# A change to a kernel

A Trainium2 kernel in Tile. Each change is traced through the code before it is run; then its result is given, and at the end why.

## The inputs

From the reference program:

~~~python
D_MODEL = 1024
BATCH = 1
SEQ = 1024
DEPTH = 1
FOX_HEAD_DIM = 64
FOX_HEADS = (D_MODEL // 2) // FOX_HEAD_DIM
FOX_WIDTH = FOX_HEADS * FOX_HEAD_DIM
RET_HEAD_DIM = 128
RET_HEADS = (D_MODEL - FOX_WIDTH) // RET_HEAD_DIM
RET_WIDTH = RET_HEADS * RET_HEAD_DIM
MIX_WIDTH = FOX_WIDTH + RET_WIDTH
D_FF = 256 * int(math.ceil(8 * D_MODEL / 3 / 256))
CONV_WIDTH = 3
Q_BLOCK = 128
RET_CHUNK = 128
ROPE_BASE = 10000.0
LN_EPS = 1e-5
GN_EPS = 1e-6
ALPHA = (2 * DEPTH) ** 0.25
BETA = (8 * DEPTH) ** -0.25
IN_SIZES = [FOX_WIDTH, FOX_WIDTH, FOX_WIDTH, FOX_HEADS,
            RET_WIDTH, RET_WIDTH, RET_WIDTH, RET_WIDTH]
IN_COLS = sum(IN_SIZES)
IN_SPLITS = [int(v) for v in np.cumsum(IN_SIZES)[:-1]]
kernel_name = "fox_retnet_hymba_deepnorm_adaln_layer"
_drawn_inputs = setup_inputs
def setup_inputs(seed: int = 0) -> dict:
    key = jax.random.key(seed)
    ks = jax.random.split(key, 16)
    f32 = jnp.float32
    x = jax.random.normal(ks[0], (BATCH, SEQ, D_MODEL), f32)
    c = jax.random.normal(ks[1], (BATCH, D_MODEL), f32)
    w_ada = jax.random.normal(ks[2], (DEPTH, D_MODEL, 6 * D_MODEL), f32) * D_MODEL ** -0.5
    b_ada = 0.01 * jax.random.normal(ks[3], (DEPTH, 6 * D_MODEL), f32)
    col_scale = np.ones((IN_COLS,), np.float32)
    fv0 = 2 * FOX_WIDTH
    col_scale[fv0:fv0 + FOX_WIDTH] = BETA
    rv0 = 3 * FOX_WIDTH + FOX_HEADS + 2 * RET_WIDTH
    col_scale[rv0:rv0 + RET_WIDTH] = BETA
    w_in = (jax.random.normal(ks[4], (DEPTH, D_MODEL, IN_COLS), f32)
            * D_MODEL ** -0.5 * jnp.asarray(col_scale))
    b_f = 2.0 + 0.1 * jax.random.normal(ks[5], (DEPTH, FOX_HEADS), f32)
    w_out = jax.random.normal(ks[6], (DEPTH, MIX_WIDTH, D_MODEL), f32) * MIX_WIDTH ** -0.5 * BETA
    ln1_g = 1.0 + 0.02 * jax.random.normal(ks[7], (DEPTH, D_MODEL), f32)
    ln1_b = 0.02 * jax.random.normal(ks[8], (DEPTH, D_MODEL), f32)
    w_up = jax.random.normal(ks[9], (DEPTH, D_MODEL, 2 * D_FF), f32) * D_MODEL ** -0.5 * BETA
    conv_w = jax.random.normal(ks[10], (DEPTH, CONV_WIDTH, 2 * D_FF), f32) * CONV_WIDTH ** -0.5
    conv_b = 0.02 * jax.random.normal(ks[11], (DEPTH, 2 * D_FF), f32)
    w_down = jax.random.normal(ks[12], (DEPTH, D_FF, D_MODEL), f32) * D_FF ** -0.5 * BETA
    ln2_g = 1.0 + 0.02 * jax.random.normal(ks[13], (DEPTH, D_MODEL), f32)
    ln2_b = 0.02 * jax.random.normal(ks[14], (DEPTH, D_MODEL), f32)
    return {"x": x, "c": c, "w_ada": w_ada, "b_ada": b_ada, "w_in": w_in,
            "b_f": b_f, "w_out": w_out, "ln1_g": ln1_g, "ln1_b": ln1_b,
            "w_up": w_up, "conv_w": conv_w, "conv_b": conv_b, "w_down": w_down,
            "ln2_g": ln2_g, "ln2_b": ln2_b}
def setup_inputs(seed=0):
    import zlib
    import numpy as np
    out = dict(_drawn_inputs(seed))
    spreads = {}
    factors = {'b_ada': 8.0,
     'b_f': 64.0,
     'ln1_g': 7.872,
     'ln1_b': 8.283,
     'conv_b': 8.0,
     'ln2_g': 7.517,
     'ln2_b': 7.871}
    for name, (base, spread) in spreads.items():
        noise = np.random.default_rng([zlib.crc32(name.encode()), seed]).standard_normal(out[name].shape)
        drawn = base * np.exp(spread * noise) if base else spread * noise
        out[name] = __import__('jax').numpy.asarray(drawn.astype(out[name].dtype))
    for name, factor in factors.items():
        out[name] = (out[name] * factor).astype(out[name].dtype)
    return out
~~~

## The kernel

This version passes the check below. Parts that the changes do not touch are left out, as marked.

~~~python
from contextlib import ExitStack
import concourse.bass as bass
import concourse.tile as tile
from concourse import mybir
from concourse.masks import make_identity
from concourse._compat import with_exitstack
F32 = mybir.dt.float32
F32R = mybir.dt.float32r
BF16 = mybir.dt.bfloat16
I32 = mybir.dt.int32
AF = mybir.ActivationFunctionType
ALU = mybir.AluOpType
P = 128
S = 1024
D = 1024
NT = S // P
ND = D // P
FH = 8
RH = 4
DFF = 2816
NFF = DFF // P
ALPHA = 2.0 ** 0.25
LN_EPS = 1e-5
# ... lines 24 to 32 stand in the diff
    tc: tile.TileContext,
    x: bass.AP,
    xT: bass.AP,
    cT: bass.AP,
    ada1: bass.AP,
    ada2: bass.AP,
    b_cols: bass.AP,
    w_ret: bass.AP,
# ... lines 41 to 55 left out
):
    nc = tc.nc
    PS = bass.MemoryType.PSUM
    gp = ctx.enter_context(tc.tile_pool(name="gp", bufs=1))
    cp = ctx.enter_context(tc.tile_pool(name="cp", bufs=1))
    sp = ctx.enter_context(tc.tile_pool(name="sp", bufs=1))
    dp = ctx.enter_context(tc.tile_pool(name="dp", bufs=1, space=bass.MemoryType.DRAM))
    NB = {"H": 16, "VM": 10, "R": 4, "X": 18, "S": 3, "T": 4}
    def slot(tag, shape, dtype, name, padded=None):
        return gp.tile(shape, dtype, tag=tag, bufs=NB[tag], name=name, padded_shape=padded)
# ... lines 66 to 72 stand in the diff
    make_identity(nc, ident)
    identb = cp.tile([P, P], BF16, tag="identb", name="identb")
    nc.vector.tensor_copy(identb, ident)
    epsc = cp.tile([P, 1], F32, tag="epsc", name="epsc")
    nc.vector.memset(epsc, LN_EPS)
    ones = cp.tile([P, P], F32, tag="ones", name="ones")
    nc.vector.memset(ones, 1.0)
    maskb = cp.tile([P, P], BF16, tag="maskb", name="maskb")
# ... lines 81 to 85 left out
    tri = cp.tile([P, P], F32, tag="tri", name="tri")
# ... lines 87 to 93 left out
    bcol = cp.tile([P, 6, ND], F32, tag="bcol", name="bcol")
    nc.sync.dma_start(bcol, b_cols)
    cse = small([P, ND], "cse")
    nc.scalar.activation(cse, cs, AF.Exp, scale=-1.0)
# ... lines 98 to 117 left out
        for _ in range(3):
            root_step(y, t, w, n, nc.vector.tensor_scalar, nc.vector.tensor_tensor)
    ps = ctx.enter_context(tc.tile_pool(name="ps", bufs=1, space=PS))
    def bank2(name):
        return ps.tile([P, 1024], F32, tag="A", bufs=2, name=name)
    def bank(name):
        return ps.tile([P, 512], F32, tag="B", bufs=4, name=name)
    def bcast_rows(src, n):
        return bass.AP(tensor=src.tensor, offset=src.offset, ap=[[0, P], [1, n]])
    order = {}
    def queued(key, fn, *args, **kw):
        if key in order:
            with tc.issue_after(order[key].ins):
                order[key] = fn(*args, **kw)
        else:
            order[key] = fn(*args, **kw)
    gates = dp.tile([2, D], F32, tag="gates", name="gates")
    gcol = cp.tile([P, 2, ND], F32, tag="gcol", name="gcol")
    csb = slot("VM", [P, D], F32, "csb")
    def row_sum(a, sl, out, first, by=None):
# ... lines 138 to 147 stand in the diff
        mm(pt, ahi, wlo, start=False, stop=False)
        mm(pt, alo, whi, start=False, stop=stop)
    def in_turn(*args, **kw):
        queued("PE", nc.tensor.matmul, *args, **kw)
    def vec(fn, **kw):
        return queued("DVE", fn, **kw)
    def vec_scalar(**kw):
        vec(nc.vector.tensor_scalar, **kw)
    def vec_tensor(**kw):
        vec(nc.vector.tensor_tensor, **kw)
    def turn(*args):
        queued("PE", nc.tensor.transpose, *args)
    blk = tc.block(name='r', schedule_with_timeline_sim=True)
    blk.__enter__()
    csp = [bank2(f"csp{q}")[:, :512] for q in range(2)]
    fa = [bank2(f"fa{i}") for i in range(2)]
    first = [fa[0][:, :512], fa[0][:, 512:], fa[1][:, :512], fa[1][:, 512:]]
    first += [bank(f"fb{i}") for i in range(3)]
    w0 = []
    mod1 = cp.tile([P, ND, 2], F32, tag="mod1", name="mod1")
# ... lines 168 to 174 stand in the diff
        queued("SP", nc.sync.dma_start, bfb, bcast_rows(b_f, FH))
        wgr = tmp([P, 512], F32, "wgr")
        queued("SP", nc.sync.dma_start, wgr[:, 0:64].rearrange("p (j h) -> p j h", h=FH), w_g)
        w1_load(3)
        lnc = cp.tile([P, 2, ND], F32, tag="lnc", name="lnc")
        queued("SP", nc.sync.dma_start, lnc, ln1_cols)
        cw = cp.tile([P, 2 * NFF, 4], F32, tag="cw", name="cw")
        return rc, bfb, wgr, lnc, cw
    def h_cuts(j):
        return [slice(0, 512), slice(512, S)] if j == 0 else [slice(0, S)]
    xts = []
    def h_load(j):
        if j >= ND:
            return
        a = [slot("VM", [P, D], F32, f"ada1_{j}_{k}") for k in range(2)]
        for k in range(2):
            queued("SP", nc.sync.dma_start, a[k], ada1[j, k])
        raw = slot("R", [P, 512], F32, f"wrr0_{j}")
# ... lines 193 to 212 left out
    def h_low(j):
        raw, w = hs[j][1], w0[j]
        queued("DVE", nc.vector.tensor_tensor,
               out=w[:, 1, :], in0=raw, in1=f(w[:, 0, :]), op=ALU.subtract)
    def h_mod(j):
        xt = hs[j][2]
        hi = slot("H", [P, S], F32R, f"hhi{j}")
        sc, sh = mod1[:, j, 0:1], mod1[:, j, 1:2]
        for sl in h_cuts(j):
            queued("ACT", nc.scalar.activation, hi[:, sl], xt[:, sl], AF.Identity,
                   scale=sc, bias=sh)
        queued("ACT", nc.scalar.activation, xt, xt, AF.Identity, scale=sc, bias=sh)
        hhi.append(hi)
    def h_lo(j):
        lo = slot("H", [P, S], F32R, f"hlo{j}")
# ... lines 228 to 233 left out
        for _ in range(n):
# ... lines 235 to 269 left out
    def w1_low(k):
        w, raw = w1[k]
        queued("DVE", nc.vector.tensor_tensor, out=w[:, 1, :], in0=raw, in1=f(w[:, 0, :]),
               op=ALU.subtract)
    for j in range(ND):
# ... lines 275 to 292 left out
        if j + 3 == ND:
            rc, bfb, wgr, lnc, cw = ret_consts()
        if j + 1 == ND:
# ... lines 296 to 300 left out
            w1 = [w for w, _ in w1]
        hi, lo = hhi[j], hlo[j]
        for t in range(3):
            for b, c in enumerate(CO):
                in_turn(first[b], (hi, hi, lo)[t][:, c * P:(c + 1) * P],
                        w0[j][:, (0, 1, 0)[t], :],
                        start=(j == 0 and t == 0), stop=(j == ND - 1 and t == 2))
    rv_d = dp.tile([NT, P, 512], F32, tag="rv_d", name="rv_d")
    V2d = dp.tile([FH, P, NT, P], F32, tag="V2d", name="V2d")
    h12d = dp.tile([2, 4, P, 512], F32, tag="h12d", name="h12d")
    mixR = dp.tile([RH, P, S], F32, tag="mixR", name="mixR")
    def row_proj(c, ws, part, pt):
        if part == 0:
            pt = bank(f"rp{c}") if c % 2 else bank2(f"rp{c}")[:, :512]
        for j in (2 * part, 2 * part + 1):
            three(pt, hhi[j][:, c * P:(c + 1) * P], hlo[j][:, c * P:(c + 1) * P],
# ... lines 317 to 332 stand in the diff
        nc.sync.dma_start(rv_d[c], t)
    def half_tiles(key):
        hop[key] = [[slot("X", [P, 2, 512], F32R, f"r{key}_{u}_{c}") for c in range(2)]
                    for u in range(2)]
    hop = {}
    def t_part(key, j, src):
        hi, lo = (hop[key][u][j // 2][:, j % 2, :] for u in range(2))
        nc.scalar.copy(hi, src)
        vec(nc.vector.tensor_tensor, out=lo, in0=src, in1=f(hi), op=ALU.subtract)
    def t_sums(j):
        if j % 2 == 0:
            for key in ("t2", "t3", "t4"):
                if j == 0:
                    hop[key] = [[], []]
                for u in range(2):
# ... lines 348 to 355 stand in the diff
            op0=ALU.mult, op1=ALU.subtract)
        t_part("t2", j, o2)
        t_part("t3", j, o1)
        t_part("t4", j, e2)
    def t_first(j):
        e1 = xts[j][:, 0:512]
        hi, lo = hhi[j][:, 512:S], hlo[j][:, 512:S]
        nc.scalar.copy(hi, e1)
        vec(nc.vector.tensor_tensor, out=lo, in0=e1, in1=f(hi), op=ALU.subtract)
    def h12_save(j):
        for u, t in enumerate((hhi[j], hlo[j])):
            nc.sync.dma_start(h12d[u, j], f(t[:, 512:S]))
# ... lines 368 to 394 stand in the diff
            in1=f(w[:, :, 0, :]), op=ALU.subtract)
        return w.rearrange("p j u h -> p j (u h)")
    L = cp.tile([P, NT, FH], F32, tag="L", name="L")
    cum_d = dp.tile([64, P], F32, tag="cum_d", name="cum_d")
    def forget_proj(n, wg):
        sl = slice(n * 512, n * 512 + 512)
        pt = bank(f"pf{n}")
        for j in range(ND):
            in_turn(pt[:2 * FH], wg[:, j, :], hhi[j][:, sl], start=(j == 0), stop=False,
                    skip_group_check=True)
            in_turn(pt[:FH], wg[:, j, 0:FH], hlo[j][:, sl], start=False, stop=(j == ND - 1),
                    skip_group_check=True)
        t = tmp([2 * FH, 512], F32, f"fT{n}")
        nc.scalar.copy(t, pt[:2 * FH])
        return t
    def forget_rows(n, t, pt):
        for i in range(4):
            c = 4 * n + i
            turn(pt[:, c * 2 * FH:(c + 1) * 2 * FH], t[:, i * P:(i + 1) * P],
                 ident[:2 * FH, :2 * FH])
    def forget_out(pt):
        src = pt[:, 0:2 * FH * NT].rearrange("p (c u h) -> p c u h", u=2, h=FH)
# ... lines 417 to 466 stand in the diff
            return h_[j][:, 0:512] if g == 1 else h_[j][:, 512:S]
        if g in (2, 3):
            return h_[j + 4][:, 0:512] if g == 2 else h_[j + 4][:, 512:S]
        return hop[{6: "t2", 7: "t3", 4: "t4"}[g]][u][j // 2][:, j % 2, :]
    def r_prod(p, g, half, pt, start, stop):
        whi, wlo = W["r", p, g]
        for j in (2 * half, 2 * half + 1):
            bh, bl = r_moving(g, 0, j), r_moving(g, 1, j)
            a, b = start and j == 0, stop and j == 3
            in_turn(pt, whi[:, j, :], bh, start=a, stop=False, skip_group_check=True)
            in_turn(pt, whi[:, j, :], bl, start=False, stop=False, skip_group_check=True)
            in_turn(pt, wlo[:, j, :], bh, start=False, stop=b, skip_group_check=True)
    sts, todo = [{} for _ in range(RH)], {}
    def at(t, fn, *args):
        todo.setdefault(t, []).append((fn, args))
    def emit(t):
        for fn, args in sorted(todo.pop(t, []), key=lambda e: RANK.index(e[0])):
            fn(*args)
    def spin(x, n):
        sl = slice(n * 512, n * 512 + 512)
# ... lines 487 to 498 stand in the diff
        t = tmp([P, 512], F32, f"th{len(spins)}")
        nc.scalar.activation(t, x[:, n * 512:n * 512 + 512], AF.Tanh, scale=0.5 * sign)
        spins[id(x), n] = t
    def swish_end(x, n):
        sl = slice(n * 512, n * 512 + 512)
        vec(nc.vector.scalar_tensor_tensor, out=x[:, sl], in0=spins[id(x), n], scalar=1.0,
            in1=x[:, sl], op0=ALU.add, op1=ALU.mult)
    def r_begin(h):
# ... lines 507 to 517 stand in the diff
        pa = bank(f"pa{h}_{c}")
        in_turn(pa[:, 0:128], k, q, start=True, stop=True)
        if c < NT - 1:
            turn(pa[:, 128:256], k, ident)
        sT = sp.tile([P, P], F32, tag="sT", bufs=3, name=f"sT{h}_{c}")
        vec(nc.vector.tensor_tensor, out=sT, in0=pa[:, 0:128], in1=st["dec"], op=ALU.mult)
# ... lines 524 to 543 stand in the diff
        po = bank(f"po{h}_{c}")
        in_turn(po[:, 0:128], st.pop(("sT", c)), st["v"][:, c, :], start=True, stop=(c == 0))
        if c > 0:
            in_turn(po[:, 0:128], st["q"][:, c * P:c * P + P], st["R"][c - 1],
# ... lines 548 to 562 stand in the diff
            root_step(*st["root"], NT, vec_scalar, vec_tensor)
            return
# ... lines 565 to 617 stand in the diff
            if k == 0 and part == 1:
                pf = bank("pfT")
# ... lines 620 to 634 stand in the diff
        e = lt("le")
        nc.scalar.activation(e, L, AF.Abs)
        nc.scalar.activation(e, e, AF.Exp, scale=-1.0)
# ... lines 638 to 679 left out
    def fox_w(h):
        raw = slot("R", [P, ND, P], F32, f"wqkr{h}")
# ... lines 682 to 698 left out
    def fox_proj(h, w, T, t, part, mm=nc.tensor.matmul):
# ... lines 700 to 702 left out
        if part == 0:
            T["pt"] = bank(f"qk{h}_{t}")
        pt = T["pt"]
        for j in (2 * part, 2 * part + 1):
# ... lines 707 to 709 left out
        if part == 3:
            nc.scalar.activation(qh[:64, sl], pt[:64], AF.Copy, scale=-0.125)
            nc.scalar.copy(ks[:64, sl], pt[64:])
            nc.vector.scalar_tensor_tensor(
                out=ql[:64, sl], in0=pt[:64], scalar=-0.125, in1=f(qh[:64, sl]),
                op0=ALU.mult, op1=ALU.subtract,
            )
            nc.vector.tensor_tensor(
                out=ks[64:, sl], in0=pt[64:], in1=f(ks[:64, sl]), op=ALU.subtract
# ... lines 719 to 739 stand in the diff
        x = up_[p][u]
        sts[h][kind] = x
        if kind == "g":
            swish(x, n, -1.0 if u else 1.0)
            at(tick + 2, swish_end, x, n)
        else:
            spin(x, n)
            at(tick + 3, spin_end, x, n)
    up_ = {}
    def r_evac(p, g, st, tick):
        X, YZ = st["X"], st["YZ"]
        lo_, hi_ = slice(0, 512), slice(512, S)
        if g in (1, 6, 5):
            t = tmp([P, 512], F32, f"r{g}_{p}")
# ... lines 754 to 762 left out
        elif g == 3:
            vec(nc.vector.tensor_tensor, out=up_[p][0][:, hi_], in0=YZ[:, hi_], in1=st[6], op=ALU.add)
            u_out(p, 0, 1, tick)
        else:
            nc.scalar.copy(up_[p][1][:, lo_], X)
            u_out(p, 1, 0, tick)
    for p in range(NP):
        st = {"X": bank(f"rX{p}"), "YZ": bank2(f"rY{p}")}
        for gi, g in enumerate(GROUPS):
            pt = {2: st["YZ"][:, 0:512], 5: st["YZ"][:, 512:S], 3: st["YZ"][:, 512:S]}.get(g, st["X"])
            for half in range(2):
                tick = 14 * p + 2 * gi + half
                emit(tick)
                r_prod(p, g, half, pt, g in (1, 2, 5), g in (2, 3, 4))
# ... lines 777 to 802 stand in the diff
                for j in range(4):
                    h12_load(j)
            if (p, gi) == (NP - 1, 5):
# ... lines 806 to 808 left out
    for h in range(FH):
        V2.append(slot("VM", [P, NT, P], F32R, f"V2_{h}"))
        nc.gpsimd.dma_start(V2[h], V2d[h])
    tick = 14 * NP
    for t in range(2):
# ... lines 814 to 825 stand in the diff
        span = (i + 1) * P
        tag = "S" if i % 2 == 0 else "R" if h < FH - 1 else "VM"
        Ssb = slot(tag, [P, S], F32, f"S{h}_{i}")
        cuts = [(0, min(max(span, 256), 512))]
        if span > 512:
            cuts.append((512, max(span, 768)))
        mn = small([P, 1], f"mn{h}_{i}")
        qs = slice(i * P, (i + 1) * P)
        pt = bank2(f"ps{h}_{i}")
# ... lines 835 to 859 left out
    def fox_turn(h, i, Ssb):
# ... lines 861 to 868 left out
        for t in range((i + 4) // 4):
# ... lines 870 to 876 left out
            src = pt[:, :n * P].rearrange("p (k q) -> p k q", q=P)
# ... lines 878 to 881 left out
    def fox_pv(h, g):
# ... lines 883 to 893 left out
        dst = mixF[h // 4, g // 2][a:a + 64, (h // 2) % 2, (g % 2) * 256:(g % 2) * 256 + 256]
        nc.scalar.copy(dst, pv[b:b + 64, :256])
        nc.vector.tensor_tensor(out=dst, in0=pv[a:a + 64, :256], in1=dst, op=ALU.add)
    AB = cp.tile([P, 2, ND], F32, tag="AB", name="AB")
# ... lines 898 to 908 left out
    def cols_lo(key, c, src, sl):
        hi, lo = hop[key][0][c][:, :, sl], hop[key][1][c][:, :, sl]
# ... lines 911 to 923 left out
        pt = bank(f"nT{i}_{q}")
# ... lines 925 to 929 left out
    def h2_out(i, q, pt):
        n, q0 = i % 2, (i // 2) * P
        for b in range(4):
            j = 4 * q + b
            nc.scalar.activation(
                hr[j // 2, n][:, j % 2, q0:q0 + P], pt[:, b * P:(b + 1) * P], AF.Identity,
                scale=AB[:, 0, j:j + 1], bias=AB[:, 1, j:j + 1],
# ... lines 937 to 954 left out
    def h2_sum1(c, sl):
        e1, o1, e2, o2 = h2_part(c, sl)
        nc.vector.tensor_tensor(out=e1, in0=e1, in1=o1, op=ALU.subtract)
    def h2_sum3(c, sl):
        e1, o1, e2, o2 = h2_part(c, sl)
        nc.vector.scalar_tensor_tensor(out=o1, in0=o1, scalar=-1.0, in1=o2, op0=ALU.mult, op1=ALU.add)
    def h2_sum2(c, sl):
        e1, o1, e2, o2 = h2_part(c, sl)
        nc.vector.scalar_tensor_tensor(out=o2, in0=e1, scalar=-1.0, in1=o2, op0=ALU.mult, op1=ALU.subtract)
    def h2_sum4(c, sl):
        e1, o1, e2, o2 = h2_part(c, sl)
# ... lines 966 to 993 left out
    def park_high(k):
        hi, raw = park[k]
        nc.scalar.copy(hi.bitcast(F32R), raw)
    def park_low(k):
        if k in park:
            hi, raw = park[k]
# ... lines 1000 to 1013 left out
    def x_load(i):
        acc = slot("VM", [P, D], F32, f"acc{i}")
# ... lines 1016 to 1027 left out
    def op_split(i, m4):
        half, q0 = i // 4, (i % 4) * P
        s_ = slot("R", [P, 2, 4, P], F32R, f"mxs{i}_{m4}")
        for k in range(2):
            if m4 == 0:
                src = mixF[k, half][:, :, q0:q0 + P]
            else:
                src = rows_[i][:, 256 * k:256 * k + 256].rearrange("p (h s) -> p h s", h=2)
# ... lines 1036 to 1059 left out
    def op_sum(i, n):
        acc, t_ = accs[i], sos[i][:, 512:1024]
# ... lines 1062 to 1067 left out
    def op_mean(i):
# ... lines 1069 to 1074 left out
        nc.scalar.activation(r, r, AF.Sqrt, scale=1.0 / D, bias=epsc)
    def op_norm(i):
        acc, r, nmu = accs[i], osum[i, "r"], osum[i, "nmu"]
        nc.vector.reciprocal(r, r)
        pins["bias"] = nc.vector.tensor_tensor(out=nmu, in0=nmu, in1=r, op=ALU.mult)
        pins["norm"] = nc.scalar.activation(acc, acc, AF.Identity, scale=r, bias=nmu)
        nc.sync.dma_start(x1d[i], acc)
# ... lines 1082 to 1084 left out
        op_mean(i)
        op_norm(i)
    NK = NFF // 2
# ... lines 1088 to 1095 stand in the diff
            with tc.issue_after(pins["nb"].ins):
                nc.sync.dma_start(td[q, k], wdq[t, k][:, n * 512:(n + 1) * 512])
    LAG = 3
    LOWS = [NT * h + i for h in range(FH - 1) for i in ((0, 3, 5) if h in (3, 5) else (3, 5))]
# ... lines 1100 to 1102 left out
    def proj(h, i):
# ... lines 1104 to 1106 left out
        elif h + 1 < FH:
            fox_proj(h + 1, w, T[h + 1], *divmod(i - 3, 4))
    for s_ in range(FH * NT + LAG + 1):
        h, i = divmod(s_, NT)
        if h < FH:
# ... lines 1112 to 1127 left out
            if k is not None:
                park_store(k)
            for v, k in LOWS.items():
                if s_ == max(v - 4, 0):
                    park_load(k)
                if s_ == v - 2:
                    with tc.issue_after(pins["exp"].ins):
# ... lines 1135 to 1137 left out
            fox_pv(r // NT, (r % NT) // 2)
        r = s_ - LAG
        if 0 <= r < FH * NT:
# ... lines 1141 to 1146 stand in the diff
            g_row = slot("S", [P, D], F32, "g_row0")
            nc.sync.dma_start(g_row, bcast_rows(gates[0], D))
        if h == FH - 1:
            for m in LOADS.get(i, ()):
# ... lines 1151 to 1155 left out
        if s_ == FH * NT:
            for q in range(2):
                x_load(q)
                sos[q] = slot("X", [P, S], F32, f"so{q}")
        if s_ == FH * NT + 1:
# ... lines 1161 to 1166 left out
    ra, rb, rs, W = {}, {}, {}, {}
# ... lines 1168 to 1172 left out
    def w_hi(raw, tag, name):
        hi = slot(tag, [P, ND, P], F32R, f"{name}h")
        lo = slot(tag, [P, ND, P], F32R, f"{name}l")
# ... lines 1176 to 1182 left out
    def w_a(ff, tag="X"):
# ... lines 1184 to 1192 left out
    def w_s(ff, tag="X"):
# ... lines 1194 to 1196 left out
    def w_d(ff, tag="X"):
# ... lines 1198 to 1202 left out
    def w_4(ff, tag="S"):
# ... lines 1204 to 1213 left out
    def prod(ff, p, pt, start, stop, sl=slice(0, 512)):
# ... lines 1215 to 1220 left out
        nc.tensor.matmul(pt, whi, bh, start=start, stop=False, skip_group_check=True)
        nc.tensor.matmul(pt, whi, bl, start=False, stop=False, skip_group_check=True)
        nc.tensor.matmul(pt, wlo, bh, start=False, stop=stop, skip_group_check=True)
# ... lines 1224 to 1235 left out
        st = ups[ff]
# ... lines 1237 to 1243 left out
        st = ups[ff]
# ... lines 1245 to 1249 left out
        st, sl = ups[ff], slice(256 * n, 256 * n + 256)
# ... lines 1251 to 1253 left out
        st = ups[ff]
# ... lines 1255 to 1265 left out
        st = ups[ff]
# ... lines 1267 to 1274 left out
        nc.scalar.activation(y, u, AF.Identity, scale=k[2], bias=cw[:, m, 3:4])
# ... lines 1276 to 1285 left out
        st = ups.pop(ff)
# ... lines 1287 to 1350 left out
    for ff in range(NFF):
# ... lines 1352 to 1360 left out
            w_a(ff + 2)
        up_43(ff)
        if ff + 2 < NFF:
# ... lines 1364 to 1369 stand in the diff
    LATE = [(4, k) for k in range(NK - 3, NK)]
    late = []
    def d_src(p, k):
        half = [slice(0, 512), slice(512, 1024)]
# ... lines 1374 to 1378 left out
    def d_prep(p, k):
        raw = slot("R", [P, 2, 512], F32, f"dr{p}_{k}")
        for u, src in enumerate(d_src(p, k)):
            nc.sync.dma_start(raw[:, u, :], src)
        tag = "X" if p == 1 and k < 4 else "HX"[k % 2]
        hi = slot(tag, [P, 2, 512], F32R, f"dh{p}_{k}")
        lo = slot(tag, [P, 2, 512], F32R, f"dl{p}_{k}")
# ... lines 1386 to 1411 left out
    def d_mm(p, k, i, pt, start, stop):
        hi, lo = dops[p, k]
# ... lines 1414 to 1418 left out
    def rest_load(i):
        acc = slot("VM" if i < 4 else "H", [P, D], F32, f"r{i}")
        nc.sync.dma_start(acc, x1d[i])
        fin[i] = [acc, small([P, 2], f"fsum{i}")]
    def finish0(i):
        acc = fin[i][0]
# ... lines 1425 to 1434 left out
    def part(i, n, src):
# ... lines 1436 to 1438 left out
    def result(i, n, src, dst, first):
        acc, sums = fin[i]
# ... lines 1441 to 1448 left out
    def finish1(i):
        acc, sums = fin[i]
# ... lines 1451 to 1458 left out
        nc.scalar.activation(ss, ss, AF.Sqrt, scale=1.0 / D, bias=epsc)
# ... lines 1460 to 1578 left out
def _tables():
    import numpy as np
    f32 = np.float32
    pos = np.arange(S, dtype=f32)
    inv = np.power(f32(10000.0), -np.arange(0, P, 2, dtype=f32) / f32(P)).astype(f32)
    ang = pos[:, None] * inv[None, :]
    co, si = np.cos(ang).T, np.sin(ang).T
    t = np.stack([np.concatenate([co, co]), np.concatenate([-si, si])]).astype(f32)
    trig = t.reshape(2, P, 2, 512).transpose(1, 2, 0, 3)
    h = np.arange(RH, dtype=np.float64)
    lg = np.log1p(-np.exp2(-5.0 - h))
    i = np.arange(P, dtype=np.float64)
    sc = P ** -0.5
# ... lines 1592 to 1600 stand in the diff
    import concourse.bacc as _bacc
    from concourse.bass_utils import run_bass_kernel_spmd as _run
    a = {k: np.asarray(v) for k, v in inputs.items()}
    x = a["x"][0]
    w_ada = a["w_ada"][0].reshape(D, 6, ND, P).transpose(1, 2, 3, 0)
    b_ada = a["b_ada"][0].reshape(6, D)
    w_in = a["w_in"][0]
    cols = b_ada.reshape(6, ND, P).transpose(2, 0, 1)
    trig, dec, rc = _tables()
    qk = np.stack([w_in[:, 0:512].reshape(D, FH, 64), w_in[:, 512:1024].reshape(D, FH, 64)], axis=2)
# ... lines 1611 to 1637 left out
    for name, v in arrs.items():
        v = np.ascontiguousarray(v)
        arrays[f"in_{name}_dram"] = v
        args.append(nc.dram_tensor(f"in_{name}_dram", v.shape, mybir.dt.from_np(v.dtype), kind="ExternalInput").ap())
    args.append(nc.dram_tensor("out_0_dram", (S, D), F32, kind="ExternalOutput").ap())
# ... lines 1643 to 1646 left out
~~~

## The check

Each version is built for the chip and then run in the instruction-level simulator with its race detector on. The run must end, and the outputs must be finite and agree with the reference within bounds. A version can fail by a data race, a semaphore race, a deadlock, NaN or inf, wrong values, a read of memory that it has not written, or a refusal by the build. The simulator fills memory that was never written with NaN and refuses most reads of bytes that still belong to an earlier tile. Tile gives a tile its slot at its first write; tiles of one tag take their slots in the order in which the code first writes them, while other ready work may be reordered; a deadlock over slots is found when the kernel is built.

## Change 1, to the kernel above

~~~diff
--- before.py
+++ after.py
@@ -24,9 +24,10 @@
 GN_EPS = 1e-6
 BIG = 1e30
 RPAIRS = [
-    [("q", 0), ("k", 0)], [("q", 1), ("k", 1)], [("g", 0), ("g", 1)],
-    [("q", 2), ("k", 2)], [("q", 3), ("k", 3)], [("g", 2), ("g", 3)],
+    [("q", 0), ("k", 0)], [("q", 1), ("k", 1)], [("q", 2), ("k", 2)],
+    [("q", 3), ("k", 3)], [("g", 0), ("g", 1)], [("g", 2), ("g", 3)],
 ]
+RGAMMA = [1.0 - 2.0 ** (-5 - h) for h in range(RH)]
 @with_exitstack
 def kernel_body(
     ctx: ExitStack,
@@ -66,7 +67,7 @@
     def tmp(shape, dtype, name):
         return sp.tile(shape, dtype, tag="T", bufs=4, name=name, padded_shape=[P, 512])
     def small(shape, name):
-        return sp.tile(shape, F32, tag="s", bufs=20, name=name)
+        return sp.tile(shape, F32, tag="s", bufs=17, name=name)
     def f(ap):
         return ap.bitcast(F32)
     ident = cp.tile([P, P], F32, tag="ident", name="ident")
@@ -138,10 +139,10 @@
         by = csb[:, sl] if by is None else by
         return dict(out=a[:, sl], in0=a[:, sl], in1=by, scale=1.0, scalar=first,
                     op0=ALU.mult, op1=ALU.add, accum_out=out)
-    def mod_part(m, j, a):
+    def mod_part(m, j, a, by):
         out = mod2[:, m, j:j + 1] if m < 2 else gcol[:, m - 2, j:j + 1]
         queued("DVE", nc.vector.tensor_tensor_reduce,
-               **row_sum(a, slice(0, D), out, bcol[:, 2 + m, j:j + 1]))
+               **row_sum(a, slice(0, D), out, bcol[:, 2 + m, j:j + 1], by))
     hhi, hlo = [], []
     def three(pt, ahi, alo, whi, wlo, start, stop, mm=nc.tensor.matmul):
         mm(pt, ahi, whi, start=start, stop=False)
@@ -168,7 +169,7 @@
     hs = {}
     CO = (4, 5, 6, 7, 0, 1, 2)
     def ret_consts():
-        rc = cp.tile([P, 3, RH], F32, tag="rc", name="rc")
+        rc = cp.tile([P, RH, NT + 1], F32, tag="rc", name="rc")
         queued("SP", nc.sync.dma_start, rc, rcols)
         w1_load(2)
         bfb = cp.tile([P, FH], F32, tag="bfb", name="bfb")
@@ -317,16 +318,13 @@
                   ws[j][:, 0, :], ws[j][:, 1, :], j == 0, j == ND - 1, in_turn)
         return pt
     def fv_out(c, pt):
-        vs = slot("S" if c % 2 else "R", [P, FH // 2, 2, P], F32R, f"vs{c}")
-        hv = pt.rearrange("p (g o d) -> p g o d", o=2, d=64)
-        for o in range(2):
-            a, b = (0, 64) if o == 0 else (64, 0)
-            hi = vs[:, :, o, a:a + 64]
-            nc.scalar.copy(hi, hv[:, :, o, :])
-            vec(nc.vector.tensor_tensor, out=vs[:, :, o, b:b + 64],
-                in0=hv[:, :, o, :], in1=f(hi), op=ALU.subtract)
+        vs = slot("S", [P, FH, 2, 64], F32R, f"vs{c}")
+        src = pt.rearrange("p (h d) -> p h d", d=64)
+        nc.scalar.copy(vs[:, :, 0, :], src)
+        vec(nc.vector.tensor_tensor, out=vs[:, :, 1, :], in0=src, in1=f(vs[:, :, 0, :]),
+            op=ALU.subtract)
         nc.sync.dma_start(V2d.rearrange("h p c d -> p h c d")[:, :, c, :],
-                          f(vs.rearrange("p g o d -> p (g o) d")))
+                          f(vs.rearrange("p h u d -> p h (u d)")))
     def rv_out(c, pt):
         t = tmp([P, 512], F32, f"rvt{c}")
         nc.scalar.copy(t, pt)
@@ -348,8 +346,8 @@
                     hop[key][u].append(slot("X", [P, 2, 512], F32R, f"r{key}_{u}_{j}"))
         e1, o1 = xts[j][:, 0:512], xts[j][:, 512:S]
         e2, o2 = xts[j + 4][:, 0:512], xts[j + 4][:, 512:S]
-        nc.gpsimd.tensor_tensor(out=e1, in0=e1, in1=o1, op=ALU.subtract)
-        nc.gpsimd.tensor_tensor(out=o1, in0=o2, in1=o1, op=ALU.subtract)
+        vec(nc.vector.tensor_tensor, out=e1, in0=e1, in1=o1, op=ALU.subtract)
+        vec(nc.vector.tensor_tensor, out=o1, in0=o2, in1=o1, op=ALU.subtract)
         vec(nc.vector.scalar_tensor_tensor, out=o2, in0=e1, scalar=-1.0, in1=o2,
             op0=ALU.mult, op1=ALU.subtract)
         vec(nc.vector.scalar_tensor_tensor, out=e2, in0=o2, scalar=-1.0, in1=e2,
@@ -368,27 +366,30 @@
     def h12_load(j):
         for u, t in enumerate((hhi[j], hlo[j])):
             nc.gpsimd.dma_start(t[:, 512:S], h12d[u, j])
-    mst = {}
-    def mod_load(n, tag="R"):
+    csd = dp.tile([D], F32, tag="csd", name="csd")
+    mst = {"n": 0, "by": csb, "at": {}}
+    def mod_load(n, tag):
         m, j = divmod(n, ND)
-        if m < 4:
-            mst["next"] = slot(tag, [P, D], F32, f"ada2_{m}_{j}")
-            nc.sync.dma_start(mst["next"], ada2[m, j])
+        mst["at"][n] = slot(tag, [P, D], F32, f"ada2_{m}_{j}")
+        nc.sync.dma_start(mst["at"][n], ada2[m, j])
+    def mod_cond(tag):
+        mst["by"] = slot(tag, [P, D], F32, f"csb{mst['n']}")
+        nc.sync.dma_start(mst["by"], bcast_rows(csd, D))
+    def mod_piece(tag=None):
+        n = mst["n"]
+        m, j = divmod(n, ND)
+        mod_part(m, j, mst["at"].pop(n), mst["by"])
+        if tag is not None:
+            mod_load(n + 1, tag)
+        mst["n"] = n + 1
     def mod_rows(m):
         pt = bank(f"gT{m}")
         turn(pt[:ND, :P], gcol[:, m, :], ident)
         row = tmp([ND, P], F32, f"grow{m}")
         nc.scalar.copy(row, pt[:ND, :P])
         nc.sync.dma_start(gates[m:m + 1, :].rearrange("o (j p) -> (o j) p", p=P), row)
-    def mod_piece(tag="R"):
-        n = mst.get("n", 0)
-        m, j = divmod(n, ND)
-        if m < 4:
-            mod_part(m, j, mst["next"])
-            mod_load(n + 1, tag)
-            mst["n"] = n + 1
     def w_gate():
-        w = sp.tile([P, ND, 2, FH], F32R, tag="dec", bufs=1, name="wg")
+        w = sp.tile([P, ND, 2, FH], F32R, tag="dec", bufs=2, name="wg")
         raw = wgr[:, 0:64].rearrange("p (j h) -> p j h", h=FH)
         nc.scalar.copy(w[:, :, 0, :], raw)
         vec(nc.vector.tensor_tensor, out=w[:, :, 1, :], in0=raw,
@@ -417,50 +418,60 @@
         vec(nc.vector.tensor_tensor, out=L, in0=src[:, :, 0, :],
             in1=bfb.unsqueeze(1).to_broadcast([P, NT, FH]), op=ALU.add)
         vec(nc.vector.tensor_tensor, out=L, in0=src[:, :, 1, :], in1=L, op=ALU.add)
-    ra, rb, rs, W = {}, {}, {}, {}
+    rw, W = {}, {}
     NP = len(RPAIRS)
-    def rw_load(p, u):
-        if p < NP:
-            t = slot("R", [P, ND, P], F32, f"rw{'ab'[u]}{p}")
-            nc.sync.dma_start(t, w_ret[2 * p + u])
-            (ra, rb)[u][p] = t
-    def rw_split(raw, name, dve):
-        hi = slot("X", [P, ND, P], F32R, f"{name}h")
-        lo = slot("X", [P, ND, P], F32R, f"{name}l")
+    def add_to(dst, src):
+        return nc.gpsimd.dma_start(dst, src, accum_op=ALU.add, max_dma_last_dim=2048)
+    def rw_load(p, k):
+        if p >= NP:
+            return
+        a, b = w_ret[2 * p], w_ret[2 * p + 1]
+        t = rw[k, p] = slot("R", [P, 4 if k == "z" else ND, P], F32, f"rw{k}{p}")
+        lo_, hi_ = slice(0, 4), slice(4, 8)
+        if k == "a":
+            nc.sync.dma_start(t, a)
+        elif k == "s":
+            nc.sync.dma_start(t[:, lo_, :], b[:, lo_, :])
+            nc.sync.dma_start(t[:, hi_, :], a[:, lo_, :])
+        elif k == "d":
+            nc.sync.dma_start(t[:, lo_, :], a[:, lo_, :])
+            nc.sync.dma_start(t[:, hi_, :], b[:, hi_, :])
+        else:
+            nc.sync.dma_start(t, a[:, hi_, :])
+    def rw_add(p, step):
+        if p >= NP:
+            return
+        a, b, t = w_ret[2 * p], w_ret[2 * p + 1], rw["s", p]
+        lo_, hi_ = slice(0, 4), slice(4, 8)
+        if step == 0:
+            add_to(t[:, lo_, :], b[:, hi_, :])
+        elif step == 1:
+            add_to(t[:, hi_, :], t[:, lo_, :])
+        elif step == 2:
+            add_to(rw["z", p], t[:, hi_, :])
+        else:
+            add_to(rw["d", p][:, lo_, :], b[:, lo_, :])
+    def rw_split(raw, name, n=ND, tag="X"):
+        if n == 4:
+            w = slot(tag, [P, 2, n, P], F32R, name)
+            hi, lo = w[:, 0], w[:, 1]
+        else:
+            hi, lo = (slot(tag, [P, n, P], F32R, f"{name}{u}") for u in "hl")
         nc.scalar.copy(hi, raw)
-        if dve:
-            vec(nc.vector.tensor_tensor, out=lo, in0=raw, in1=f(hi), op=ALU.subtract)
-        else:
-            nc.gpsimd.tensor_tensor(out=lo, in0=raw, in1=f(hi), op=ALU.subtract)
-        return [(hi[:, k:k + 4, :], lo[:, k:k + 4, :]) for k in (0, 4)]
+        vec(nc.vector.tensor_tensor, out=lo, in0=raw, in1=f(hi), op=ALU.subtract)
+        return [(hi[:, k:k + 4, :], lo[:, k:k + 4, :]) for k in range(0, n, 4)]
     def rw_a(p):
         if p < NP:
-            W["r", p, 1], W["r", p, 2] = rw_split(ra[p], f"rwA{p}", True)
+            W["r", p, 1], W["r", p, 2] = rw_split(rw["a", p], f"rwA{p}")
     def rw_s(p):
         if p < NP:
-            a, b = ra[p], rb[p]
-            s = rs[p] = slot("R", [P, ND, P], F32, f"rws{p}")
-            nc.gpsimd.tensor_tensor(out=s[:, 0:4, :], in0=b[:, 0:4, :], in1=b[:, 4:8, :],
-                                    op=ALU.add)
-            nc.gpsimd.tensor_tensor(out=s[:, 4:8, :], in0=s[:, 0:4, :], in1=a[:, 0:4, :],
-                                    op=ALU.add)
-            W["r", p, 5], W["r", p, 6] = rw_split(s, f"rwS{p}", False)
+            W["r", p, 5], W["r", p, 6] = rw_split(rw["s", p], f"rwS{p}")
     def rw_d(p):
         if p < NP:
-            a, b = ra[p], rb[p]
-            nc.gpsimd.tensor_tensor(out=b[:, 0:4, :], in0=a[:, 0:4, :], in1=b[:, 0:4, :],
-                                    op=ALU.add)
-            W["r", p, 7], W["r", p, 4] = rw_split(b, f"rwD{p}", False)
+            W["r", p, 7], W["r", p, 4] = rw_split(rw["d", p], f"rwD{p}")
     def rw_z(p):
         if p < NP:
-            a, s = ra[p], rs[p]
-            nc.gpsimd.tensor_tensor(out=a[:, 4:8, :], in0=a[:, 4:8, :], in1=s[:, 4:8, :],
-                                    op=ALU.add)
-            w = slot("S", [P, 2, 4, P], F32R, f"rwZ{p}")
-            nc.scalar.copy(w[:, 0], a[:, 4:8, :])
-            vec(nc.vector.tensor_tensor, out=w[:, 1], in0=a[:, 4:8, :], in1=f(w[:, 0]),
-                op=ALU.subtract)
-            W["r", p, 3] = (w[:, 0], w[:, 1])
+            W["r", p, 3], = rw_split(rw["z", p], f"rwZ{p}", 4, "S")
     def r_moving(g, u, j):
         h_ = (hhi, hlo)[u]
         if g in (1, 5):
@@ -487,12 +498,12 @@
         sw = tmp([P, 512], F32, f"sw{len(spins)}")
         nc.scalar.copy(sw[:64], x[64:, sl])
         nc.scalar.copy(sw[64:], x[:64, sl])
-        nc.gpsimd.tensor_tensor(out=sw, in0=sw, in1=tab[n][:, 1, :], op=ALU.mult)
         spins[id(x), n] = sw
     spins = {}
     def spin_end(x, n):
         sl = slice(n * 512, n * 512 + 512)
         sw = spins[id(x), n]
+        vec(nc.vector.tensor_tensor, out=sw, in0=sw, in1=tab[n][:, 1, :], op=ALU.mult)
         vec(nc.vector.tensor_tensor, out=x[:, sl], in0=x[:, sl], in1=tab[n][:, 0, :], op=ALU.mult)
         vec(nc.vector.tensor_tensor, out=x[:, sl], in0=x[:, sl], in1=sw, op=ALU.add)
     def swish(x, n, sign):
@@ -507,11 +518,12 @@
         st = sts[h]
         st["v"] = slot("VM", [P, NT, P], F32, f"rv{h}")
         nc.sync.dma_start(st["v"], rv_d[:, :, h * P:(h + 1) * P].rearrange("c p d -> p c d"))
-        st["dec"] = sp.tile([P, P], F32, tag="dec", bufs=1, name=f"dec{h}")
+        st["dec"] = sp.tile([P, P], F32, tag="dec", bufs=2, name=f"dec{h}")
         nc.sync.dma_start(st["dec"], decay[h])
-        st["o"] = slot("VM", [P, NT, P], F32, f"ro{h}")
         st["mv"] = sp.tile([P, NT, 2], F32, tag="mv", bufs=2, name=f"mv{h}")
         st["R"] = []
+        if h == 0:
+            sts.append(bank2("rR"))
     def r_scores(h, c):
         st, cs_ = sts[h], slice(c * P, c * P + P)
         q, k = st["q"][:, cs_], st["k"][:, cs_]
@@ -524,20 +536,17 @@
         st["sT", c] = sT
         if c < NT - 1:
             kz = sp.tile([P, P], F32, tag="kz", bufs=2, name=f"kz{h}_{c}")
-            nc.scalar.activation(kz, pa[:, 128:256], AF.Copy, scale=rc[:, 0, h:h + 1])
+            nc.scalar.activation(kz, pa[:, 128:256], AF.Copy, scale=rc[:, h, c:c + 1])
             st["kz", c] = kz
     def r_state(h, c):
         if c == NT - 1:
             return
         st = sts[h]
-        pb = bank(f"pb{h}_{c}")
-        in_turn(pb[:, 0:128], st.pop(("kz", c)), st["v"][:, c, :], start=True, stop=True)
-        R = sp.tile([P, P], F32, tag="Rs", bufs=3, name=f"R{h}_{c}")
-        if c == 0:
-            vec(nc.vector.tensor_copy, out=R, in_=pb[:, 0:128])
-        else:
-            vec(nc.vector.scalar_tensor_tensor, out=R, in0=st["R"][-1],
-                scalar=rc[:, 1, h:h + 1], in1=pb[:, 0:128], op0=ALU.mult, op1=ALU.add)
+        acc = sts[RH][:, h * P:(h + 1) * P]
+        in_turn(acc, st.pop(("kz", c)), st["v"][:, c, :], start=(c == 0), stop=(c == NT - 2),
+                skip_group_check=True)
+        R = sp.tile([P, P], F32, tag="Rs", bufs=2, name=f"R{h}_{c}")
+        nc.scalar.activation(R, acc, AF.Copy, scale=RGAMMA[h] ** (P * c))
         st["R"].append(R)
     def r_rows(h, c):
         st = sts[h]
@@ -548,15 +557,15 @@
                     start=False, stop=True)
         bs = small([P, 6], f"bs{h}_{c}")
         vec(nc.vector.bn_stats, out=bs, in_=po[:, 0:128])
-        nc.scalar.copy(st["o"][:, c, :], po[:, 0:128])
+        nc.scalar.copy(st["v"][:, c, :], po[:, 0:128])
         vec(nc.vector.bn_aggr, out=st["mv"][:, c, :], in_=bs)
     def r_norm(h, part):
         st = sts[h]
         if part == 0:
             t, r = small([P, NT], f"gt{h}"), small([P, NT], f"gr{h}")
-            vec(nc.vector.tensor_scalar, out=t, in0=st["mv"][:, :, 1], scalar1=rc[:, 2, h:h + 1],
+            vec(nc.vector.tensor_scalar, out=t, in0=st["mv"][:, :, 1], scalar1=rc[:, h, NT:NT + 1],
                 scalar2=None, op0=ALU.mult)
-            vec(nc.vector.tensor_scalar, out=t, in0=t, scalar1=rc[:, 2, h:h + 1], scalar2=GN_EPS,
+            vec(nc.vector.tensor_scalar, out=t, in0=t, scalar1=rc[:, h, NT:NT + 1], scalar2=GN_EPS,
                 op0=ALU.mult, op1=ALU.add)
             st["root"] = [r, t, small([P, NT], f"wg{h}")]
             root_seed(r, t, vec_scalar)
@@ -565,53 +574,65 @@
         r, t, w = st["root"]
         for _ in range(2):
             root_step(r, t, w, NT, vec_scalar, vec_tensor)
-        vec(nc.vector.tensor_scalar, out=r, in0=r, scalar1=rc[:, 2, h:h + 1],
+        vec(nc.vector.tensor_scalar, out=r, in0=r, scalar1=rc[:, h, NT:NT + 1],
             scalar2=(-0.5 if h % 2 else 0.5), op0=ALU.mult, op1=ALU.mult)
         mr = small([P, NT], f"mr{h}")
         vec(nc.vector.scalar_tensor_tensor, out=mr, in0=st["mv"][:, :, 0], scalar=-1.0, in1=r,
             op0=ALU.mult, op1=ALU.mult)
         st["r"], st["mr"] = r, mr
         for c in range(NT):
-            o = st["o"][:, c, :]
+            o = st["v"][:, c, :]
             nc.scalar.activation(o, o, AF.Identity, scale=r[:, c:c + 1], bias=mr[:, c:c + 1])
     def r_gate(h, n):
         st, sl = sts[h], slice(n * 512, n * 512 + 512)
         pt = bank(f"py{h}_{n}")
         for i in range(4):
-            turn(pt[:, i * P:(i + 1) * P], st["o"][:, 4 * n + i, :], ident)
+            turn(pt[:, i * P:(i + 1) * P], st["v"][:, 4 * n + i, :], ident)
         g = st["g"][:, sl]
         vec(nc.vector.tensor_tensor, out=g, in0=pt, in1=g, op=ALU.mult)
         nc.sync.dma_start(mixR[h, :, sl], g)
     RANK = (r_begin, r_rows, r_state, r_scores, spin_end, swish_end, r_norm, r_gate)
     for b, c in enumerate(CO):
         fv_out(c, first[b])
+    nc.sync.dma_start(csd, csb[0:1, :])
     for j in range(4):
         h12_save(j)
     wg = w_gate()
-    for u in range(2):
-        rw_load(0, u)
+    for k in "aszd":
+        rw_load(0, k)
     pt = None
     for part in range(4):
         pt = row_proj(3, w0, part, pt)
         if part == 1:
             t_sums(0)
     fv_out(3, pt)
+    rw_add(0, 0)
+    rw_add(0, 3)
+    mod_load(0, "VM")
     for k, c in enumerate((4, 5, 6, 7)):
         for part in range(4):
             pt = row_proj(c, w1, part, pt)
             if part == 1 and k < 3:
                 t_sums(k + 1)
+            if part == 3:
+                mod_piece("VM")
+        if k == 0:
+            rw_add(0, 1)
+        if k == 1:
+            rw_add(0, 2)
+        if k == 3:
+            rw_a(0)
+            rw_load(1, "a")
         rv_out(c, pt)
     fT = [forget_proj(n, wg) for n in range(2)]
-    rw_a(0)
     for j in range(4):
         t_first(j)
     rw_s(0)
+    rw_load(1, "s")
     tab = []
     for n in range(2):
         tab.append(slot("S", [P, 2, 512], F32, f"tab{n}"))
         nc.sync.dma_start(tab[n], trig[:, n])
-    mod_load(0, "VM")
     for k, c in enumerate((0, 1, 2, 3)):
         for part in range(4):
             pt = row_proj(c, w1, part, pt)
@@ -620,15 +641,20 @@
                 for n in range(2):
                     forget_rows(n, fT[n], pf)
                 forget_out(pf)
-            if part % 2:
+            if part == 3:
                 mod_piece("VM")
             if k == 1 and part == 2:
+                rw_z(0)
+                rw_load(1, "z")
+                rw_add(1, 0)
+            if k == 2 and part == 2:
                 rw_d(0)
-            if k == 2 and part == 2:
-                rw_z(0)
+                rw_load(1, "d")
+                rw_add(1, 1)
+            if k == 3 and part == 1:
+                rw_add(1, 3)
+                rw_add(1, 2)
         rv_out(c, pt)
-        if k == 0:
-            rw_load(1, 0)
     def lt(name):
         return sp.tile([P, NT, FH], F32, tag="lt", bufs=4, name=name)
     def log_forget():
@@ -719,21 +745,18 @@
             )
             nc.scalar.copy(qh[64:, sl], f(qh[:64, sl]))
             nc.vector.tensor_copy(ql[64:, sl], f(ql[:64, sl]))
-    START = {0: 18, 1: 34, 2: 60, 3: 75}
     for h in range(RH):
-        p = (0, 1, 3, 4)[h]
-        wide = (2, 2, 2, 1)[h]
-        at(START[h] - 2, r_begin, h)
+        t0 = 14 * h + 19
+        at(t0 - 2, r_begin, h)
         for c in range(NT):
-            t = START[h] + wide * c
+            t = t0 + 2 * c
             at(t, r_scores, h, c)
-            at(t + wide, r_state, h, c)
-            at(t + (5 if wide == 2 else 2), r_rows, h, c)
-        t = START[h] + 7 * wide + (6 if wide == 2 else 3)
-        at(t, r_norm, h, 0)
-        at(t + 1, r_norm, h, 1)
+            at(t + 3, r_state, h, c)
+            at(t + 5, r_rows, h, c)
+        at(t0 + 22, r_norm, h, 0)
+        at(t0 + 23, r_norm, h, 1)
         for n in range(2):
-            at(max(t + 3 + n, 14 * (2 if h < 2 else 5) + 17 + h % 2), r_gate, h, n)
+            at(14 * (5 + h // 2) + 3 + 2 * (h % 2) + n, r_gate, h, n)
     GROUPS = (1, 2, 6, 5, 7, 3, 4)
     def u_out(p, u, n, tick):
         kind, h = RPAIRS[p][u]
@@ -777,26 +800,29 @@
             r_evac(p, g, st, tick)
             if gi == 0 and p > 0:
                 rw_d(p)
+                rw_load(p + 1, "d")
+                rw_add(p + 1, 1)
+            if gi == 1 and p > 0:
+                rw_add(p + 1, 3)
             if gi == 2:
+                rw_add(p + 1, 2) if p > 0 else None
                 rw_a(p + 1)
+                rw_load(p + 2, "a")
             if gi == 4:
                 rw_s(p + 1)
+                rw_load(p + 2, "s")
             if gi == 6:
                 rw_z(p + 1)
-            if gi == 1:
-                rw_load(p + 1, 1)
-            if gi == 6:
-                rw_load(p + 2, 0)
+                rw_load(p + 2, "z")
+                rw_add(p + 2, 0)
             if (p, gi) == (0, 2):
                 Lp = log_forget()
             if (p, gi) == (0, 5):
                 cum = cum_forget(Lp)
             if (p, gi) == (1, 0):
                 cum_store(cum)
-            if gi % 2 == 1 or gi == 6:
-                mod_piece("VM")
-            if (p, gi) == (4, 1):
-                mod_rows(0)
+            if p < 2 and gi % 2 or p == 0 and gi in (2, 6):
+                mod_piece("VM" if mst["n"] < 2 * ND - 1 else None)
             if (p, gi) == (NP - 1, 1):
                 w = fox_w(0)
             if (p, gi) == (NP - 1, 3):
@@ -814,12 +840,11 @@
         for part in range(4):
             emit(tick)
             tick += 1
-            if (t, part) == (0, 2):
-                mod_rows(1)
             fox_proj(0, w, T[0], t, part, in_turn)
     while todo:
         emit(min(todo))
     blk.__exit__(None, None, None)
+    order.clear()
     mixF = {}
     def fox_scores(h, i, T, beside=None):
         qh, ql, ks, nb = T["qh"], T["ql"], T["ks"], T["nb"]
@@ -1088,8 +1113,6 @@
     sd = dp.tile([4, NK, P, 512], F32, tag="sd", name="sd")
     td = dp.tile([4, NK, P, 512], F32, tag="td", name="td")
     wdq = w_down.rearrange("(k t p) d -> t k p d", t=2, p=P)
-    def add_to(dst, src):
-        return nc.gpsimd.dma_start(dst, src, accum_op=ALU.add, max_dma_last_dim=2048)
     def down_base(m):
         for q, k in [divmod(v, NK) for v in range(m, 4 * NK, FH)]:
             t, n = ((0, 0), (1, 1), (1, 1), (1, 0))[q]
@@ -1141,6 +1164,13 @@
             fox_turn(r // NT, r % NT, Sb.pop(r))
         if h < FH and not (i >= 3):
             proj(h, i)
+        if (h, i) == (0, 0):
+            mod_cond("X")
+            mod_load(2 * ND, "X")
+        if 1 <= h <= 4 and i in (1, 5):
+            mod_piece("X" if (h, i) != (4, 5) else None)
+        if (h, i) == (5, 1):
+            mod_rows(0)
         if h == FH - 1 and i == 0:
             for q in range(2):
                 op_load(q)
@@ -1364,6 +1394,13 @@
             w_4(ff + 1)
         w_load(ff + 3, 0)
         geglu(ff)
+        if ff == 1:
+            mod_cond("X")
+            mod_load(3 * ND, "X")
+        if 2 <= ff < 2 + ND:
+            mod_piece("X" if ff < 1 + ND else None)
+        if ff == 3 + ND:
+            mod_rows(1)
     g_row = slot("S", [P, D], F32, "g_row1")
     nc.sync.dma_start(g_row, bcast_rows(gates[1], D))
     dops = {}
@@ -1592,9 +1629,9 @@
     m = -np.exp(-(i[:, None] + 1.0) * lg[None, :]) * sc
     dec = np.where(i[None, :, None] <= i[None, None, :], m.T[:, :, None], 0.0)
     zeta = -np.exp((P - 1.0 - i)[:, None] * lg[None, :]) * sc
-    gch = np.broadcast_to(np.exp(P * lg)[None, :], (P, RH))
+    chunk = np.exp(-P * lg[:, None] * np.arange(NT)[None, :])
     xi = np.exp((i + 1.0)[:, None] * lg[None, :])
-    rc = np.stack([zeta, gch, xi], axis=1)
+    rc = np.concatenate([zeta[:, :, None] * chunk[None], xi[:, :, None]], axis=2)
     return trig.astype(f32), dec.astype(f32), rc.astype(f32)
 def kernel(**inputs):
     import numpy as np
~~~

### Trace

1. Hunks in order.
- `RPAIRS` puts q/k of heads 0..3 first, then g; `RGAMMA` is new.
- Tag "s" goes from 20 to 17 buffers.
- `mod_part` takes `by`.
- `rc` becomes [P, RH, NT+1].
- `fv_out` uses tag S only, with hi then lo for every head.
- `t_sums` moves two subtractions to VectorE.
- DRAM tile `csd`, `mod_cond` and rewritten `mod_load`/`mod_piece`; "dec" gets 2 buffers.
- `rw_load`/`rw_add` build sums by accumulating DMA in R slots.
- `spin` moves its multiply into `spin_end`.
- State accumulates in PSUM tile `rR`; tag Rs goes from 3 to 2; `st["o"]` becomes `st["v"]`.
- New ticks; `order.clear()`; modulation pieces move into the attention and feed-forward loops.
- The host builds the new `rc`.

2. State arithmetic. `kz` is scaled by zeta·exp(-P·lg·c), and R is `acc` times `RGAMMA[h] ** (P * c)`. The term of chunk c' therefore carries gamma^(P(c-c')), which is the old recurrence. At c=0 the factor is 1. For head 0 at c=6, (31/32)^768 is about 2.6e-11 against a factor exp(-P·lg·c) near 4e10, harmless in fp32. `RGAMMA` and the host's `log1p(-exp2(-5-h))` agree. Column NT is xi, and all three reads use `NT:NT + 1`.

3. Do groups in `rR` clear one another? All four heads lie in columns 0:512, one bank. The PSUM page of the Trainium skill says that a `first_mm` matmul clears the whole bank's bits in its quadrants. Head h updates at t0+3, t0+5, ..., t0+15, and head h+1 starts at t0+17. PE is chained by `in_turn`, so no older group is still open. Each ACT read between updates is a synchronized partial read, which the same page permits.

4. Bank slots. Tag A has 2. `rY0` is written at tick 2, `rY1` at 16, and `rR` at 22, after `rY0` is evacuated. `rR` keeps one slot until tick 76, while `rY2`..`rY5` take the other in succession. Each predecessor's last read, group 3's evacuation, is traced before the next group 2. The wait costs time only.

5. Rs with 2 buffers: R(c) is read by rows(c+1) at t0+2c+7. R(c+2) is written on that tick, and `RANK` puts `r_rows` before `r_state`. It fits. kz: at t0+14 the live tiles are kz6 and the next head's kz0, which is two.

6. sT with 3 buffers. At t0+14 both scores(h,7) and scores(h+1,0) run, and sT5, sT6, sT7 and sT'0 make four. Is that a cycle? The DVE write of sT'0 needs po(h,5), traced at t0+15. PE before it has only that tick's r_prod for group 6 into X, whose earlier evacuation precedes sT'0. po(h,5) takes the bank of po(h,4), whose DVE and ACT reads are earlier too. PE proceeds and sT5 is freed. sT'1 likewise waits for po(h,6) one tick later, and sT'2 for po(h,7), emitted before that tick's r_prod. By sT'3 the surplus is gone. No cycle.

7. In-place output: v[c] is read by r_state at t0+2c+3 and by po at t0+2c+5. The copy into `st["v"][:, c, :]` reads po, so it follows both.

8. VM with 10 slots, assuming `up_` is two VM tiles per pair (its allocation is left out). At ticks 61..66: v0..v3, q2, k2, q3, k3, g0, g1 are ten at most. Pair 5 takes the places of q2, k2. `V2` follows as gates free v and g. During the projections csb, two modulation tiles and the remaining xts also fit if xts are VM; that tag is left out.

9. Readiness: k of pair h gets its last `spin_end` at 14h+16, and scores begin at 14h+19. g of pair 4 ends at 71 with gates from 73; pair 5 ends at 85 with gates from 87. Norm of head 3 is at 83 and 84. The moved sw multiply precedes the add that uses it.

10. Weight sums. s_lo = b_lo + b_hi; s_hi = a_lo + s_lo; z = a_hi + s_hi; d_lo = a_lo + b_lo, d_hi = b_hi. All four equal the old sums. For p=1 every step is traced before `rw_a(1)`. For p=2: z and add 0 after gi 6 of p=0; d, add 1, add 3, add 2 at gi 0, 1, 2 of p=1, ahead of `rw_s(2)` at gi 4. Four R tiles are each reloaded after their split. The DMA page requires SWDGE for accumulate and a completion wait on the same bytes; the queue is gpsimd and these are tracked tiles, so Tile inserts waits. Destination elements are distinct.

11. X and S during retention: A, S, D weights are each replaced after their groups, leaving six beside twelve hop tiles. Z plus two tabs fill S. The one-element unpacking matches `range(0, 4, 4)`.

12. V layout: odd heads formerly had lo in the lower half. `fox_pv` copies `pv[b:b + 64]` and adds `pv[a:a + 64]`, which is symmetric in the halves. Same sum.

13. Modulation count: 4+4 in the projections, 5 at p=0, 3 at p=1 gives n=0..15, and the last loads nothing. Piece 16 is loaded at (0,0), with eight pieces for h=1..4, then `mod_rows(0)` at (5,1), before g_row0 in head 7. Piece 24 is loaded at ff=1, with eight pieces at ff=2..9, rows at 11, before g_row1. The extra X tiles for `by` and ada2 compete with tiles whose allocations are left out; no printed line shows a cycle.

14. `csd` gets `csb[0:1, :]`. csb multiplies every partition's row alike, so row 0 should serve. The destination is 1-D [1024] against [1,1024]: equal element counts, but the builder's shape rule is not printed. The broadcast read has the `gates` form.

15. Space: rc 48 B to 144 B pads from 64 to 160, +96. Three small slots at 32 B give back at least 96. dec +512 and Rs -512. The total does not grow. Seventeen small slots cover retention's four norm tiles plus bs; the late users are partly unseen.

16. Nothing printed fails. The remaining exposure is the 1-D DMA and the X slots in late loops. The riskiest new access is the shared-bank accumulation in `rR`, closed by `at(t + 3, r_state, h, c)` with head spacing 14. A pass is forecast.

Verdict before the run: it passes the check (chance of passing: 70 in 100).

### Result

The version passed the check. It also gave the right result on a Trainium2 chip.

## Why change 1 passed

A near version deadlocked:

~~~text
DeadlockException: Deadlock detected!
Tile rwa1_690 (needed by I-691, InstDMACopy from kernel.py::432) is waiting for a slot of tag 'R' of pool 'gp' (bufs=4); all of that tag's slots are held by rwa0_540, rwd0_547, rws0_542, rwz0_545.
Tile rwA0l_687 (needed by I-689, InstTensorTensor from kernel.py::132) is waiting for a slot of tag 'X' of pool 'gp' (bufs=18); all of that tag's slots are held by rt2_0_0_563, rt2_0_2_654, rt2_1_0_564, rt2_1_2_655, rt3_0_0_565, rt3_0_2_656, rt3_1_0_566, rt3_1_2_657, rt4_0_0_567, rt4_0_2_658, rt4_1_0_568, rt4_1_2_659, rwA0h_686, xt0_118, xt1_127, xt2_135, xt3_177, xt7_333.
[cut]
~~~

From that version to this one:

~~~diff
--- before.py
+++ after.py
@@ -390,5 +390,5 @@
         nc.sync.dma_start(gates[m:m + 1, :].rearrange("o (j p) -> (o j) p", p=P), row)
     def w_gate():
-        w = sp.tile([P, ND, 2, FH], F32R, tag="dec", bufs=1, name="wg")
+        w = sp.tile([P, ND, 2, FH], F32R, tag="dec", bufs=2, name="wg")
         raw = wgr[:, 0:64].rearrange("p (j h) -> p j h", h=FH)
         nc.scalar.copy(w[:, :, 0, :], raw)
@@ -519,5 +519,5 @@
         st["v"] = slot("VM", [P, NT, P], F32, f"rv{h}")
         nc.sync.dma_start(st["v"], rv_d[:, :, h * P:(h + 1) * P].rearrange("c p d -> p c d"))
-        st["dec"] = sp.tile([P, P], F32, tag="dec", bufs=1, name=f"dec{h}")
+        st["dec"] = sp.tile([P, P], F32, tag="dec", bufs=2, name=f"dec{h}")
         nc.sync.dma_start(st["dec"], decay[h])
         st["mv"] = sp.tile([P, NT, 2], F32, tag="mv", bufs=2, name=f"mv{h}")
@@ -546,5 +546,5 @@
         in_turn(acc, st.pop(("kz", c)), st["v"][:, c, :], start=(c == 0), stop=(c == NT - 2),
                 skip_group_check=True)
-        R = sp.tile([P, P], F32, tag="Rs", bufs=3, name=f"R{h}_{c}")
+        R = sp.tile([P, P], F32, tag="Rs", bufs=2, name=f"R{h}_{c}")
         nc.scalar.activation(R, acc, AF.Copy, scale=RGAMMA[h] ** (P * c))
         st["R"].append(R)
@@ -621,13 +621,13 @@
         if k == 1:
             rw_add(0, 2)
+        if k == 3:
             rw_a(0)
             rw_load(1, "a")
-        if k == 3:
-            rw_s(0)
-            rw_load(1, "s")
         rv_out(c, pt)
     fT = [forget_proj(n, wg) for n in range(2)]
     for j in range(4):
         t_first(j)
+    rw_s(0)
+    rw_load(1, "s")
     tab = []
     for n in range(2):
@@ -753,5 +753,5 @@
             at(t, r_scores, h, c)
             at(t + 3, r_state, h, c)
-            at(t + 6, r_rows, h, c)
+            at(t + 5, r_rows, h, c)
         at(t0 + 22, r_norm, h, 0)
         at(t0 + 23, r_norm, h, 1)
~~~

The tight place is tag X, 18 slots, during the first `rv_out` loop. `t_sums(2)`, run at k=1, completes twelve hop tiles. xt0 to xt3 stay live until `t_first(j)`, and xt7 until `t_sums(3)` at k=2.

The near version called `rw_a(0)` at k=1: 12 + 5 + rwA0h = 18, so rwA0l had no slot. The message lists exactly those holders. The pending write is a `vec` subtraction, and `queued("DVE", ...)` places the DVE work of `t_sums(3)` and `t_first`, which would free xt tiles, behind it. That closes the cycle. The wait of rwa1 for an R slot likely follows from it, since rwa0 is freed only by that split.

Here `if k == 3:` stands before `rw_a(0)`. By then xt7 is dead, and 12 + 4 + 2 = 18 fits exactly. `rw_s(0)` needs two more slots and now follows the `t_first` loop, where four are free: 12 + 2 + 2 = 16. At its old place it would have needed 20 (not run separately). The deciding rule, the slot count against the queue order, comes from the code and the message.

The trace in hindsight. The forecast was right, but no step closed the risk that the near run shows. Step 11 counts X only in retention, "six beside twelve hop tiles", which is correct there; the first projection loop was never counted.

Step 8 rested on a guess, "also fit if xts are VM": the message holds xt0, xt1, xt2, xt3 and xt7 in tag X. Step 16 accordingly puts the X exposure "in late loops", while the tight point is `rw_a(0)`, at 18 of 18.

The recounted ticks, sums and piece counts of steps 3, 5, 6, 9, 10 and 13 hold. Steps 13 and 14 left the late X slots and the 1-D `csd` copy open; the pass settles both, and the chip run gave the right result.

To carry over. When operand splits are moved among projections on a chained vector queue, count the tag's live tiles at each split's trace position, and check that the work freeing a needed slot is queued before it.
